# A change to a kernel

A Trainium2 kernel in raw Bass. Each change is traced through the code before it is run; then its result is given, and at the end why.

## The inputs

From the reference program:

~~~python
D_MODEL = 1024
BATCH = 1
SEQ = 128
DEPTH = 1
DEC_BATCH = 1
DEC_SEQ = 512
PAST_LEN = 128
GRID_W = 64
RMS_EPS = 1e-6
S5_WIDTH = D_MODEL // 2
S5_GROUP = 16
S5_GROUPS = S5_WIDTH // S5_GROUP
S5_STATE = 64
HG_HEADS = 4
HG_DK = 128
HG_DV = (D_MODEL // 2) // HG_HEADS
HG_WIDTH = HG_HEADS * HG_DV
HG_KW = HG_HEADS * HG_DK
HG_CHUNK = 64
N_EXPERTS = 16
N_GROUPS = 4
EXPERTS_PER_GROUP = N_EXPERTS // N_GROUPS
TOP_K = 2
D_FF = D_MODEL
MOE_BLOCK = 128
IN_COLS = S5_WIDTH + 3 * HG_KW + 2 * HG_WIDTH + 2 * D_MODEL
IN_SPLITS = (S5_WIDTH, S5_WIDTH + HG_KW, S5_WIDTH + 2 * HG_KW, S5_WIDTH + 3 * HG_KW,
             S5_WIDTH + 3 * HG_KW + HG_WIDTH, S5_WIDTH + 3 * HG_KW + 2 * HG_WIDTH,
             S5_WIDTH + 3 * HG_KW + 2 * HG_WIDTH + D_MODEL)
kernel_name = 'hybrid_s5_hgrn2_moe_diffusion_step'
~~~

The reference program's inputs, by name, type and shape:

~~~text
x_prompt: float32 [1, 128, 1024]
x_sample: float32 [1, 512, 1024]
state_s5_re: float32 [1, 1, 2, 32, 64]
state_s5_im: float32 [1, 1, 2, 32, 64]
state_hg: float32 [1, 1, 2, 4, 128, 128]
c: float32 [1, 1024]
c_ctx: float32 [1024]
w_ada: float32 [1, 1024, 6144]
b_ada: float32 [1, 6144]
norm1_w: float32 [1, 1024]
norm2_w: float32 [1, 1024]
w_in: float32 [1, 1024, 5120]
s5_lam_re: float32 [1, 2, 32, 64]
s5_lam_im: float32 [1, 2, 32, 64]
s5_log_step: float32 [1, 2, 32]
s5_b_re: float32 [1, 32, 64, 16]
s5_b_im: float32 [1, 32, 64, 16]
s5_c_re: float32 [1, 32, 16, 64]
s5_c_im: float32 [1, 32, 16, 64]
s5_d: float32 [1, 32, 16]
s5_w_glu: float32 [1, 512, 512]
s5_b_glu: float32 [1, 512]
hg_lb_logits: float32 [1, 2, 512]
hg_norm_w: float32 [1, 512]
w_br_s5: float32 [1, 512, 1024]
w_br_hg: float32 [1, 512, 1024]
w_out: float32 [1, 1024, 1024]
router_w: float32 [1024, 16]
router_b: float32 [16]
moe_w_gate: float32 [1, 16, 1024, 1024]
moe_w_up: float32 [1, 16, 1024, 1024]
moe_w_down: float32 [1, 16, 1024, 1024]
norm_f_w: float32 [1024]
~~~

## The kernel

This version passes the check below. Parts that the changes do not touch are left out, as marked.

~~~python
import itertools
import numpy as np
import concourse.bass as bass
from concourse import mybir
from contextlib import ExitStack
F32 = mybir.dt.float32
I32 = mybir.dt.int32
U8 = mybir.dt.uint8
ALU = mybir.AluOpType
ACT = mybir.ActivationFunctionType
AX = mybir.AxisListType
P = 128
D = 1024
KD = D // P
SAMPLE = 512
# ... lines 16 to 18 left out
CH = TOK // P
SCH = SAMPLE // P
EPS = 1e-6
BLK = 8
NB = TOK // BLK
# ... lines 24 to 28 left out
KW = (2 * BLK - 1) * GC
TWO_PI = 6.283185307179586
MAGIC = 12582912.0
HEADS = 4
LEVELS = 7
# ... lines 34 to 39 stand in the diff
X_ROWS = (NBLK + 2) * MB
Y_ROWS = NBLK * MB
DFF = 1024
KF = DFF // P
STAGED = 10
# ... lines 45 to 62 left out
CONST = {"ident": (0, 128), "ones": (128, 128), "before": (256, 128), "lower": (384, 16), "eps": (400, 1),
         "select": (402, 2), "ident32": (404, 32)}
CONST_COLS = 448
def hybrid_step(nc, x_t, x_rows, pos_rows, small, const, masks, stream, w_out, norm_f, hg_state, router_w,
                w_gate, w_up, w_down, y_rows, s5_new, hg_new):
    ctx = ExitStack()
    with ctx:
        def sem(name):
            return ctx.enter_context(nc.semaphore(name))
        base = nc.sbuf_base
        base = (base + 63) // 64 * 64
        def at(name, offset, shape, dt=F32):
            return nc.alloc_sbuf_tensor_at(name, shape, dt, offset=base + offset)
# ... lines 76 to 85 left out
        mask = put("masks", [P, SMALL_LEVELS, TILE], U8)
# ... lines 87 to 107 left out
        qs0 = top[0]
# ... lines 109 to 126 left out
        att_d = put("att_diagonal", [P, CH, HEADS, TILE])
# ... lines 128 to 132 left out
        mask_f = at("masks_f32", ff0 + 20480, [P, SMALL_LEVELS, TILE])
        rms = at("rms", qs0, [P, 2, HALF])
# ... lines 135 to 151 left out
        g_hg = at("g_out", qs0, [P, HEADS, TOK])
# ... lines 153 to 156 left out
        merged = at("merged", qs0, [P, KD, TOK])
        gates = at("gates", qs0 + 20480, [P, 2, 2, 2, HALF])
        mtmp = at("merge_tmp", qs0 + 30720, [P, 2, HALF])
        diag = at("row_diag", qs0 + 33280, [P, 2, 512])
        a2_row = at("scale2_row", pool0, [P, 2, D])
        b2_row = at("shift2_row", pool0 + 8192, [P, 2, D])
        wo = at("w_out_sb", pool0 + 30720, [P, KD, D])
        xp = at("x_and_pos", pool0 + 63488, [P, 2, 2, D])
        x2 = at("x2", small_end, [P, CH, D])
        g2_row = at("gate2_row", ring0, [P, 2, D])
        nf_row = at("norm_f_row", ring0 + 8192, [P, D])
        g1_row = at("gate1_row", gone, [P, 2, D])
        h2 = at("h2", qs0 + 20480, [P, CH, D])
        h2_t = [at(f"h2_t{c}", ring0 + 12288 + 4096 * (c % 3), [P, KD, P]) for c in range(CH)]
        zero = at("zero", end, [P, 512])
        pick = at("last_tokens", ring0 + 17408, [P, 2, CH, 2, MB])
        pick0 = at("first_tokens", ring0 + 22528, [P, CH, MB])
        pick_t = at("last_tokens_t", qs0, [P, 2, CH, P])
# ... lines 175 to 183 left out
        rbias = at("router_bias", end + 7168, [P, 2, EXPERTS])
        raw = at("router_raw", end + 7296, [P, CH, EXPERTS])
        part = at("router_parts", end + 7616, [P, 2, P])
        assert end + 7616 + 1024 <= top[0]
        rms2 = at("row_rms", gone + 24 * 320 + 2560 + 320, [P, 8 * CH])
# ... lines 189 to 195 stand in the diff
        silu = at("silu_tmp", qs0 + 8192, [P, 2, 256])
        acts = at("activations", qs0 + 10240, [P, 2, 256])
        y_last = at("y_last", qs0 + 12288, [P, 2, 2, 512])
        got = [at(f"gathered{i}", qs0 + 20480 + i * 4096, [P, D])[:, :] for i in range(4)]
        b_at = SMALL["b_re"][0]
        y_last_rows = y_last[:, :, :, :].rearrange("p u v n -> p (u v n)")
        stage = [at("staged0", end + 4096, [P, D])[:, :], sm[:, b_at:b_at + D], at("staged2", ring0 + 12288, [P, D])[:, :],
                 y_last_rows[:, 0:D], y_last_rows[:, D:2 * D], at("staged5", qs0 + 36864, [P, D])[:, :]] + got
        assert end + 8192 <= top[0] and len(stage) == STAGED and qs0 + 40960 <= end - 23 * 4096
        fin = [at(f"final{i}", pool0 + (10 + i) * 4096, [P, D]) for i in range(CH)]
        fsq = at("final_sq", pool0 + 15 * 4096, [P, D])
        ps = ctx.enter_context(nc.psum_tensor("ps", [P, 8, 512], F32))
        def pair(job):
            n = job % 3
            return ps[:, 2 * n:2 * n + 2, 0:HALF]
        def pair_flat(job):
            n = job % 3
            return ps[:, 2 * n:2 * n + 2, :]
        def bank(job):
            return ps[:, 6 + job % 2, :]
        u_dram = nc.dram_tensor("u_scratch", [4, P, BLK, NB], F32, kind="Internal").ap()
        g_dram = nc.dram_tensor("g_scratch", [GROUPS, GC, BLK, NB], F32, kind="Internal").ap()
        x_sorted = nc.dram_tensor("x_sorted", [X_ROWS, D], F32, kind="Internal").ap()
        y_sorted = nc.dram_tensor("y_sorted", [Y_ROWS, D], F32, kind="Internal").ap()
# ... lines 220 to 233 left out
        gu_in = [sem(f"gu_in{s}") for s in range(KF)]
        dn_in = [sem(f"dn_in{s}") for s in range(KF)]
# ... lines 236 to 241 left out
        gu_done = sem("gu_done")
# ... lines 243 to 260 left out
        hg0_in = sem("hg0_in")
        states_ready = sem("states_ready")
        rw_in = sem("rw_in")
        rw_ready = sem("rw_ready")
# ... lines 265 to 271 stand in the diff
        got_in = [sem(f"got_in{s}") for s in range(CH)]
# ... lines 273 to 279 stand in the diff
        y_last_ready = sem("y_last_ready")
        summed = sem("summed")
        c_ready = sem("c_ready")
        step_ready = sem("step_ready")
# ... lines 284 to 301 left out
        xt_copied = sem("xt_copied")
# ... lines 303 to 342 left out
        ident, ones = con("ident"), con("ones")
# ... lines 344 to 348 left out
        Y_ZERO = (EXPERTS - 2) * MB
# ... lines 350 to 383 left out
        def _(sp):
# ... lines 385 to 390 left out
            with sp.Fori(1, TILES // RING) as i:
                for s in range(RING):
                    sp.wait_ge(tile_used, i * RING + (s - RING + 1))
                    sp.dma_start(ring[:, s, :, :], stream[bass.ds(i * RING + s, 1), :, :, :]
# ... lines 395 to 426 left out
            def next_expert(n, staged):
                b = sp.value_load(rint[0:1, bass.ds(n + START, 1)], min_val=0, max_val=NBLK)
                e = sp.value_load(rint[0:1, bass.ds(n + EXPERT, 1)], min_val=0, max_val=EXPERTS - 1)
# ... lines 430 to 433 left out
            def load_staged(e, s):
                sp.dma_start(stage[s], (w_gate, w_up)[s % 2][bass.ds(e, 1), s // 2, :, :, :]
                             .rearrange("a p k c -> p (a k c)")).then_inc(stage_in[s], 16)
            def load_rest(b, e, staged):
                sp.wait_ge(gu_done, b * KF + (staged // 2 + 1))
                sp.sem_inc(gate_free, 1)
                for f in range(staged // 2, KF):
                    if f > staged // 2:
                        sp.wait_ge(gu_done, b * KF + (f + 1))
                    sp.dma_start(w_slot[3 * f][:, :, :], w_gate[bass.ds(e, 1), f, :, :, :]
                                 .rearrange("a p k c -> p (a k) c")).then_inc(gu_in[f], 16)
                    sp.dma_start(w_slot[3 * f + 1][:, :, :], w_up[bass.ds(e, 1), f, :, :, :]
# ... lines 446 to 450 left out
                for f in range(KF):
                    sp.wait_ge(down_done, b * KF + (f + 1))
                    sp.dma_start(w_slot[3 * f + 2][:, :, :], w_down[bass.ds(e, 1), f, :, :, :]
                                 .rearrange("a p k c -> p (a k) c")).then_inc(dn_in[f], 16)
            sp.wait_ge(act_took, h2_job("L", CH - 1) + 1)
            sp.wait_ge(route_ready, 1)
            first_b = sp.value_load(rint[0:1, START + 1:START + 2], min_val=0, max_val=NBLK)
            second = sp.value_load(rint[0:1, EXPERT + 1:EXPERT + 2], min_val=0, max_val=EXPERTS - 1)
# ... lines 459 to 467 stand in the diff
            with sp.Fori(2, EXPERTS - 1) as n:
                next_expert(n, STAGED)
            with sp.Fori(EXPERTS - 1, EXPERTS) as n:
                next_expert(n, 0)
# ... lines 472 to 485 left out
        def _(pool):
# ... lines 487 to 502 left out
            for r in range(0, X_ROWS, P):
                n = min(P, X_ROWS - r)
                pool.dma_start(x_sorted[r:r + n, :].rearrange("r (h d) -> r h d", h=2), bc(zero[0:n, :], 1, 2))\
# ... lines 506 to 537 left out
            for c in range(CH):
                for j in range(2):
                    pool.indirect_dma_start(out=x_sorted, out_offset=bass.IndirectOffsetOnAxis(ap=dest(c, j), axis=0),
                                            in_=h2[:, c, :], in_offset=None).then_inc(x_scattered, 16)
# ... lines 542 to 544 left out
            with pool.Fori(1, EXPERTS - 1) as n:
                b = pool.value_load(rint[0:1, bass.ds(n + START, 1)], min_val=0, max_val=NBLK)
                for s in range(STAGED):
# ... lines 548 to 550 left out
                    if s % 2 == 0:
                        pool.wait_ge(gu_done, b * KF + (f + 1))
# ... lines 553 to 560 left out
            for c in range(CH):
                if c >= 2:
                    pool.wait_ge(got_used, c - 1)
                for j in range(2):
                    pool.indirect_dma_start(out=got[2 * (c % 2) + j], out_offset=None, in_=y_sorted,
                                            in_offset=bass.IndirectOffsetOnAxis(ap=dest(c, j), axis=0))\
                        .then_inc(got_in[c], 16)
        @block.scalar
        def _(act):
# ... lines 570 to 577 left out
            def take(job, out, func, src=None, **kw):
                act.wait_ge(for_act, job + 1)
                nc.scalar.activation(out, pair(job) if src is None else src, func, **kw).then_inc(act_took, 1)
            def take_rows(job, out, count):
                take(job, out[:, 0:count * P], ACT.Copy, pair_flat(job)[:, 0, 0:count * P])
# ... lines 583 to 592 left out
            nc.scalar.activation(rms[:, :, :], pair(A["ss1"]), ACT.Ln, scale=1.0 / D, bias=eps).then_inc(rms_log, 1)
# ... lines 594 to 606 left out
            def halves(ap):
                return ap.rearrange("p (a t) -> p a t", a=2)
            for m in range(4):
                act.wait_ge(for_act, A["u"] + m + 1)
                for a in range(2):
                    last = nc.scalar.activation(u_perm[:, m, :, a * (NB // 2):(a + 1) * (NB // 2)],
                                                pair(A["u"] + m)[:, a, :].rearrange("p (b s) -> p s b", s=BLK), ACT.Copy)
                last.then_inc(act_took, 1)
            act.wait_ge(mask_ready, 1)
            for c in range(CH):
                take(A["v"] + c, v[:, c, :], ACT.Copy, pair_flat(A["v"] + c)[:, 0, :])
            for n in range(8):
                d, ri, half = n // 4, n // 2 % 2, n % 2
                job = A["gt"] + n
                take(job, gt[d][:, ri, 8 * half:8 * half + 8, :].rearrange("p (a i) c -> p a (i c)", a=2), ACT.Copy,
                     pair_flat(job))
            for n in range(8):
# ... lines 624 to 626 left out
                src = pair(job).rearrange("p a (i b) -> p a i b", b=NB)
                act.wait_ge(for_act, job + 1)
                one = src[:, :, :, 0:SB - 1] if d == 0 else src[:, :, :, SB - 1:0:-1]
                two = src[:, :, :, SB:NB] if d == 0 else src[:, :, :, NB - 1:SB - 1:-1]
                nc.scalar.activation(xh[:, 1:SB, c0:c0 + 8].rearrange("p s (a i) -> p a i s", a=2), one, ACT.Copy)
                nc.scalar.activation(xh[:, SB + 1:NB + 1, c0:c0 + 8].rearrange("p s (a i) -> p a i s", a=2), two,
                                     ACT.Copy).then_inc(act_took, 1)
            for m in range(4):
                take(A["ff"] + m, halves(ff[:, m, :]), ACT.Sigmoid)
            def take_fb(m):
                take(fb_job(m), halves(fb[:, m, :]), ACT.Sigmoid)
            def take_q(m):
                take(q_job(m), halves(q[:, m, :]), ACT.Silu)
# ... lines 640 to 646 left out
            def take_out_gate(i):
                take(mid_job("O", i), halves(g_hg[:, i, :]), ACT.Silu)
# ... lines 649 to 655 left out
            def join(level, pieces):
                half = 1 << level
                for p in pieces:
                    src, to = ((kd[0], k_both), (kd[1], k_both), (qd[0], q_both), (qd[1], q_both))[p]
# ... lines 660 to 663 left out
                    nc.scalar.activation(sides(to[level % 2], half)[side], sides(src, half)[side], ACT.Copy)\
                        .then_inc(both_ready, 1)
            def take_keys(d):
                for n in range(4):
# ... lines 668 to 670 left out
                    take(job, kd_t[:, n, :, :].rearrange("p h d -> p (h d)"), ACT.Copy, pair_flat(job)[:, 0, :])
# ... lines 672 to 743 left out
            def square2(c):
                act.wait_ge(x2_ready, c + 1)
                nc.scalar.activation(h2[:, c, :], x2[:, c, :], ACT.Square, accum_out=rms2[:, c:c + 1])\
                    .then_inc(ss2_sum, 1)
                act.wait_ge(ss2_sum, c + 1)
                nc.scalar.activation(rms2[:, 8 + c:9 + c], rms2[:, c:c + 1], ACT.Sqrt, scale=1.0 / D, bias=eps)\
                    .then_inc(ss2_ready, 1)
            def take_h2(c):
                job = h2_job("T", c)
                act.wait_ge(for_act, job + 1)
                nc.scalar.activation(h2_t[c][:, :, :].rearrange("p (a k) t -> p a k t", a=2),
                                     pair_flat(job).rearrange("p a (k t) -> p a k t", t=P), ACT.Copy)\
                    .then_inc(act_took, 1)
            def take_logit(c):
# ... lines 758 to 760 left out
                take(job, part[:, c % 2, :], ACT.Copy, pair_flat(job)[:, 0, 0:P])
# ... lines 762 to 772 left out
            take_logit(3)
            square2(4)
            take_h2(4)
            take_logit(4)
# ... lines 777 to 800 stand in the diff
            with act.Fori(0, NBLK) as i:
                with act.If(i < last2):
                    for a in range(2):
                        act.wait_ge(gu_done, i * KF + (4 * a + 4))
# ... lines 805 to 812 stand in the diff
                        act.dma_start(y_sorted[bass.ds(i * MB, MB), 512 * half:512 * half + 512],
                                      y_blk[MB * half:MB * half + MB, :]).then_inc(y_stored, 16)
                act.nop()
            for u in range(2):
                for a in range(2):
                    act.wait_ge(gu_done, last2 * KF + (u * KF + 4 * a + 4))
# ... lines 819 to 828 stand in the diff
            nc.scalar.activation(turned[:, 512:1024], ps[:, 5, :], ACT.Copy)
            nc.scalar.activation(turned[:, 1024:1280], ps[:, 6, 0:256], ACT.Copy).then_inc(pick_taken, 1)
            nc.scalar.activation(rms2[:, 32:33], eps, ACT.Sqrt)
            for c in range(CH):
# ... lines 833 to 836 left out
                nc.scalar.activation(rms2[:, 24 + c:25 + c], rms2[:, 16 + c:17 + c], ACT.Sqrt, scale=1.0 / D, bias=eps)\
                    .then_inc(fss_ready, 1)
        @block.vector
        def _(dve):
# ... lines 841 to 853 left out
            def pos_add():
                xs = x_tt[:, :, 0:SAMPLE].rearrange("p k (r c) -> p k r c", c=64)
                row = bc(par("pos_row").rearrange("p (k r) -> p k r", r=8), 3, 64)
                col = bc(par("pos_col").rearrange("p (k c) -> p k c", c=64), 2, 8)
                for k in range(4):
                    vec.tensor_tensor(xs[:, k, :, :], xs[:, k, :, :], row[:, k, :, :], ALU.add)
                    last = vec.tensor_tensor(xs[:, 4 + k, :, :], xs[:, 4 + k, :, :], col[:, k, :, :], ALU.add)
                last.then_inc(x_ready, 1)
            def norm2(c):
# ... lines 863 to 865 left out
                done(vec.scalar_tensor_tensor(h2[:, c, :], x2[:, c, :], rms2[:, 8 + c:9 + c], a2_row[:, cv, :],
                                                    ALU.mult, ALU.mult))
                vec.tensor_tensor(h2[:, c, :], h2[:, c, :], b2_row[:, cv, :], ALU.add).then_inc(h2_ready, 1)
# ... lines 869 to 947 left out
            def vectors(job, j0, count):
                dve.wait_ge(for_dve, job + 1)
                bias = bc(par("b_ada")[:, j0:j0 + count], 2, 2)
                src = bank(job)[:, 0:2 * count].rearrange("p (j v) -> p j v", v=2)
                took(vec.tensor_tensor(mod[:, j0:j0 + count, :], src, bias, ALU.add), job)
# ... lines 953 to 982 left out
            def take_kernels():
                for n in range(4):
                    job = V["k"] + n
                    dve.wait_ge(for_dve, job + 1)
                    src = bank(job).rearrange("p (j d c) -> p j d c", j=2, d=2)
# ... lines 988 to 1032 left out
            vec.nop().then_inc(scan_done, 1)
# ... lines 1034 to 1044 left out
            def gate_s5(m):
                dve.wait_ge(act_took, mid_job("G", m) + 1)
                out = y_s5[:, m, :].rearrange("p (b t) -> p t b", t=BLK)
                src = g_t[:, m, :].rearrange("p (t b) -> p t b", t=BLK)
                gate = sig_glu[:, :, :].rearrange("p a n -> p (a n)").rearrange("p (t b) -> p t b", t=BLK)
                vec.tensor_tensor(out, src, gate, ALU.mult).then_inc(glu_used, 1)
# ... lines 1051 to 1092 left out
            def take_tiles():
                for a, (c0, c1) in enumerate(TILE_CHUNKS):
                    job = att_job(f"N5{a}")
                    dve.wait_ge(for_dve, job + 1)
                    src = compact(job, c1 - c0)
# ... lines 1098 to 1102 left out
            def take_halves():
                for a, (c0, c1) in enumerate(HALF_CHUNKS):
                    job = att_job(f"N6{a}")
                    dve.wait_ge(for_dve, job + 1)
                    src = bank(job)[:, 0:(c1 - c0) * HEADS * 64].rearrange("p (n t) -> p n t", t=64)
# ... lines 1108 to 1112 left out
            def add_states(d):
                for n, c in enumerate(KV_CHUNKS[d]):
                    job = att_job(("KF", "KB")[d] + str(n))
                    dve.wait_ge(for_dve, job + 1)
                    src = bank(job).rearrange("p (h v) -> p h v", h=HEADS)
# ... lines 1118 to 1164 left out
            vec.nop().then_inc(y_s5_ready, 1)
# ... lines 1166 to 1180 left out
            vec.nop().then_inc(dec_ready, 1)
# ... lines 1182 to 1186 left out
            vec.nop().then_inc(att_ready, 1)
# ... lines 1188 to 1194 left out
            vec.nop().then_inc(states_ready, 1)
# ... lines 1196 to 1208 left out
            ROWS = ((g1_row, mod[:, 16:24, :]), (a2_row, scale2[:, :, :]), (b2_row, mod[:, 24:32, :]),
                    (g2_row, mod[:, 40:48, :]))
            def make_diag(n):
                src = ROWS[n // 4][1][:, 4 * (n % 2):4 * (n % 2) + 4, n // 2 % 2]
# ... lines 1213 to 1276 left out
            vec.nop().then_inc(raw_logit, 1)
# ... lines 1278 to 1325 left out
            note(vec.tensor_tensor(pick0[:, :, :], bc(par("count")[:, 0:MB], 1, CH), bc(tile3(N_POS)[:, :, 0], 2, MB),
                                   ALU.is_equal))
            settle()
            vec.tensor_tensor(pick0[:, :, :], pick0[:, :, :], bc(tile3(N_M)[:, :, 0], 2, MB), ALU.mult)\
                .then_inc(pick0_ready, 1)
            cnt, ov, inc, ob, start, after = (rt[:, n, 0:16] for n in (N_CNT, N_OV, N_INC, N_OB, N_START, N_AFTER))
            more = TOK // MB - 1
            over = rcmp[:, 0, 0:EXPERTS * more].rearrange("p (e j) -> p e j", e=EXPERTS)
            done(vec.tensor_scalar(ov, cnt, 1.0 / MB, None, ALU.mult))
# ... lines 1335 to 1351 left out
            done(vec.scalar_tensor_tensor(tile3(N_ROW), bc(start, 1, CH), float(MB), tile3(N_POS), ALU.mult, ALU.add))
# ... lines 1353 to 1378 left out
            done(vec.tensor_scalar(rt[:, N_D5, 10:11], ob[:, 0:1], float(-MB), float(2 * MB), ALU.mult, ALU.add))
            vec.nop().then_inc(route_ready, 1)
            slots = bc(par("count")[:, 0:MB], 1, CH)
            hit1, hit2 = (rcmp[:, j, :].rearrange("p (c t) -> p c t", c=CH) for j in range(2))
            def last_places():
                done(vec.tensor_tensor(rt[:, N_A, 0:10], rt[:, N_D5, 0:10],
                                       rt[:, N_D5, 10:11].broadcast_to((P, 10)), ALU.add))
                note(vec.tensor_scalar(rt[:, N_A, 10:20], rt[:, N_A, 0:10], float(-MB), None, ALU.add))
            def last_hits(u):
                settle()
                note(vec.tensor_tensor(hit1, slots, bc(rt[:, N_A, 10 * u:10 * u + 5], 2, MB), ALU.is_equal))
                done(vec.tensor_tensor(hit2, slots, bc(rt[:, N_A, 10 * u + 5:10 * u + 10], 2, MB), ALU.is_equal))
                note(vec.tensor_tensor(hit1, hit1, bc(rt[:, N_GS, 20:25], 2, MB), ALU.mult))
                note(vec.tensor_tensor(hit2, hit2, bc(rt[:, N_GS, 25:30], 2, MB), ALU.mult))
# ... lines 1393 to 1396 left out
            last2 = dve.value_load(rint[0:1, LAST2:LAST2 + 1], min_val=EXPERTS - 2, max_val=NBLK - 2)
            def add_gathered(n):
# ... lines 1399 to 1401 left out
                row = got[2 * (c % 2) + j]
                if part == 0:
                    dve.wait_ge(got_in[c], 32)
                if part < 2:
                    note(vec.scalar_tensor_tensor(row, row, rt[:, N_GS, 20 + 5 * j + c:21 + 5 * j + c],
# ... lines 1407 to 1409 left out
                note(vec.tensor_tensor(x2[:, c, :], x2[:, c, :], row, ALU.add))
                if part == 3:
                    settle()
                    vec.nop().then_inc(got_used, 1)
            def take_last(u, cv):
                for half in range(2):
                    rows = slice(MB * half, MB * half + MB)
                    last = vec.tensor_tensor(y_last[rows, u, cv, :], ps[rows, 4, :],
                                             g2_row[rows, cv, 512 * half:512 * half + 512], ALU.mult)
# ... lines 1419 to 1424 stand in the diff
                if a == 0:
                    last_places()
                last_hits(a)
# ... lines 1428 to 1433 stand in the diff
            with dve.Fori(1, NBLK) as i:
                with dve.If(i < last2):
# ... lines 1436 to 1441 stand in the diff
                dve.nop()
            added = [0]
            def add_some(count):
                for _ in range(count):
                    add_gathered(added[0])
                    added[0] += 1
            for u, (ahead, beside, behind) in enumerate(((0, 0, 6), (3, 6, 5))):
                add_some(ahead)
                dve.wait_ge(silu_ready, last2 * 2 + (2 * u + 1))
                take_prod(0)
# ... lines 1452 to 1457 stand in the diff
                take_last(u, 1)
                dve.wait_ge(y_last_ready, 2 * u + 2)
                vec.nop().then_inc(y_copied, 1)
            for c in range(CH):
                dve.wait_ge(summed, c + 1)
                vec.tensor_tensor(fin[c][:, :].rearrange("p (a n) -> p a n", a=2), ps[:, 2 * (c % 2):2 * (c % 2) + 2, :],
# ... lines 1464 to 1468 left out
        def _(pe):
            mm = nc.tensor.matmul
# ... lines 1471 to 1486 left out
            def project(job, t, used=1, by_row=False):
                act_bank(job)
                w = tile(t)
                for k in range(KD):
                    if by_row:
                        pe.wait_ge(h_ready, k + 1)
                    for a in range(2):
                        last = mm(pair(job)[:, a, :], w[:, k, :], h_t[:, k, a * HALF:(a + 1) * HALF],
# ... lines 1495 to 1499 left out
            def half_project(job, t, a, used=1):
                act_bank(job)
                w = tile(t)
                for k in range(KD):
                    last = mm(pair(job)[:, a, :], w[:, k, :], h_t[:, k, a * HALF:(a + 1) * HALF], start=(k == 0),
# ... lines 1505 to 1510 left out
            def ada(job, t0, count):
                act_bank(job)
                for j in range(count):
                    w = tile(t0 + j)
                    for k in range(KD):
                        rows = slice(32 * (k % 4), 32 * (k % 4) + 32)
                        last = mm(pair_flat(job)[rows, 0, j * P:(j + 1) * P], csil[:, k, :], w[:, k, :],
# ... lines 1518 to 1522 left out
            def select(job, raw, rows, j0, count):
                pe.wait_ge(act_took, raw + 1)
                for j in range(count):
                    last = mm(bank(job)[:, 2 * (j0 + j):2 * (j0 + j) + 2], rows[:, j * P:(j + 1) * P],
# ... lines 1527 to 1534 left out
            def outputs(c):
                job = V["o"] + c
                dve_bank(job)
                for h in range(HEADS):
                    out = bank(job)[:, h * P:(h + 1) * P]
                    last = mm(out, v[:, c, h * P:(h + 1) * P], att[:, c, h, :], start=True, stop=(c == SCH))
                    if c < SCH:
                        for d in range(2):
                            last = mm(out, st[:, d, c, h, :], qd[d][:, h, c * P:(c + 1) * P], start=False,
                                      stop=(d == 1))
                last.then_inc(for_dve, 1)
            def gate(n, halves=(0, 1)):
                for a in halves:
# ... lines 1548 to 1550 left out
            def square_sums(k0, k1):
                for k in range(k0, k1):
                    for a in range(2):
                        last = mm(pair(A["ss1"])[:, a, :], ones, x_sq[:, k, a * HALF:(a + 1) * HALF], start=(k == 0),
# ... lines 1555 to 1578 left out
            for c in range(CH):
                job = A["v"] + c
                act_bank(job)
                for m in range(4):
                    for k in range(KD):
                        last = mm(pair_flat(job)[:, 0, m * P:(m + 1) * P], h_t[:, k, c * P:(c + 1) * P],
# ... lines 1585 to 1589 left out
            for n in range(8):
# ... lines 1591 to 1594 left out
                for i in range(8):
                    last = nc.tensor.transpose(pair_flat(job)[:, i // 4, (i % 4) * P:(i % 4) * P + P],
                                               gpre[d][:, ri, 8 * half + i, :, :].rearrange("p s c -> p (s c)"), ident)
# ... lines 1598 to 1600 left out
            for n in range(8):
# ... lines 1602 to 1604 left out
                for i in range(8):
                    pr = 8 * half + i
                    for g2 in range(2):
                        last = mm(pair(job)[g2 * STATE:(g2 + 1) * STATE, i // 4, (i % 4) * NB:(i % 4 + 1) * NB],
# ... lines 1609 to 1753 left out
            tile_products("D", k_sum, q)
# ... lines 1755 to 1776 left out
            across("N5", TILE_CHUNKS, TILE)
# ... lines 1778 to 1814 left out
            def spread(n):
# ... lines 1816 to 1818 left out
                mm(bank(job), ones, diag[:, n % 2, :], start=True, stop=True).then_inc(for_dve, 1)
            pe.wait_ge(y_s5_ready, 1)
            for m in range(KD):
                for w in range(2):
# ... lines 1823 to 1828 left out
                    for a in range(2):
                        job = br_job(2 * m + w, a)
                        dve_bank(job)
                        for k in range(4):
                            last = mm(bank(job)[:, 0:HALF], br[:, 4 * w + k, :], y[:, k, a * HALF:(a + 1) * HALF],
# ... lines 1834 to 1841 left out
            pe.nop().then_inc(tile_used, owed[0])
            def turn_h2(c):
# ... lines 1844 to 1846 left out
                for k in range(KD):
                    last = nc.tensor.transpose(pair_flat(job)[:, k // 4, (k % 4) * P:(k % 4 + 1) * P],
                                               x2[:, c, k * P:(k + 1) * P], ident)
                last.then_inc(for_act, 1)
            def logits(c):
# ... lines 1852 to 1855 left out
                for kk in range(2):
                    for g in range(4):
                        last = mm(pair_flat(job)[32 * g:32 * g + 32, 0, 0:P], rw_scaled[:, cv, 2 * g + kk, :],
                                  h2_t[c][:, 2 * g + kk, :], start=(kk == 0), stop=(kk == 1))
                last.then_inc(for_act, 1)
            def sums(c):
# ... lines 1862 to 1864 left out
                mm(bank(job)[:, 0:EXPERTS], part[:, c % 2, :], con("ident32")[:, 0:EXPERTS], start=True, stop=True)\
# ... lines 1866 to 1869 left out
            for k in range(KD):
                last = mm(bank(job)[:, 0:2 * EXPERTS], ones, rw_shift[:, k, :, :].rearrange("p v e -> p (v e)"),
# ... lines 1872 to 1875 left out
            for c in range(CH):
                for half in range(2):
                    job = wo_job(f"W{c}{half}")
                    dve_bank(job)
                    for k in range(KD):
                        last = mm(bank(job), merged[:, k, c * P:(c + 1) * P], wo[:, k, 512 * half:512 * half + 512],
# ... lines 1882 to 1899 left out
            pe.wait_ge(sel_ready, 1)
            job = V["prefix"]
            dve_bank(job)
            mm(bank(job)[:, 0:80], con("before"), rt[:, 5, :], start=True, stop=True)
# ... lines 1904 to 1913 stand in the diff
                    for w in range(2):
                        rows = w_slot[3 * s + w][:, :, :].rearrange("p k c -> p (k c)")
                        for g in range(2):
                            at_col = 512 * k2 + 256 * g
                            last = mm(ps[MB * g:MB * g + MB, 2 * half + w, 0:256], x_blk_t[:, 2 * kp + k2, :],
                                      rows[:, at_col:at_col + 256], start=(kp == 0 and k2 == 0), stop=(kp == 3 and k2 == 1))
                last.then_inc(gu_done, 1)
            def turn_act(a):
                for j in range(2):
                    last = nc.tensor.transpose(ps[:, 5 + 2 * a, j * P:(j + 1) * P], acts[:, a, j * P:(j + 1) * P], ident)
                last.then_inc(act_turned, 1)
            def down(f):
                for half in range(2):
                    last = mm(ps[MB * half:MB * half + MB, 4, :], act_t[:, 4 * (f // 4) + 2 * (f % 2) + f // 2 % 2, :],
                              w_slot[3 * f + 2][:, 4 * half:4 * half + 4, :].rearrange("p k c -> p (k c)"),
# ... lines 1929 to 1941 stand in the diff
                gates(s)
                if s == 4:
                    pe.wait_ge(prod_ready, 1)
                    turn_act(0)
            for f in range(KF):
                if f == 2:
                    pe.wait_ge(prod_ready, 2)
                    turn_act(1)
                if f % 4 == 0:
# ... lines 1951 to 1959 stand in the diff
                with pe.If(i < blocks):
                    e = pe.value_load(rint[0:1, bass.ds(i, 1)], min_val=0, max_val=EXPERTS - 1)
                    pe.wait_ge(xt_copied, i + 1)
                    for s in range(KF):
# ... lines 1964 to 1971 left out
                    for f in range(KF):
                        if f == 2:
                            pe.wait_ge(prod_ready, i * 2 + 2)
                            turn_act(1)
                        if f % 4 == 0:
                            pe.wait_ge(act_ready, i * 2 + (f // 4 + 1))
# ... lines 1978 to 1992 stand in the diff
            last.then_inc(pick_turned, 1)
            pe.wait_ge(pick_taken, 1)
            def add_last(c, u):
                cv = 0 if c < SCH else 1
                pe.wait_ge(y_last_ready, 2 * u + cv + 1)
                for half in range(2):
                    rows = slice(MB * half, MB * half + MB)
                    last = mm(ps[:, 2 * (c % 2) + half, :], pick_t[rows, u, c, :], y_last[rows, u, cv, :],
# ... lines 2001 to 2010 left out
def _tiles(w, n):
    k = w.shape[0] // P
    return w.reshape(k, P, n, P).transpose(2, 1, 0, 3)
def _constants():
# ... lines 2015 to 2018 left out
    cst[:, 384:400] = np.tril(np.ones((EPG, EPG)), -1).reshape(-1)
# ... lines 2020 to 2022 left out
    cst[:, 404:436] = np.tile(np.eye(TILE), (P // TILE, 1))
    masks = np.zeros((P, SMALL_LEVELS, TILE), np.float32)
    s, t = np.arange(P)[:, None] % TILE, np.arange(TILE)[None, :]
# ... lines 2026 to 2029 left out
def _positions():
    quarter = D // 4
# ... lines 2032 to 2036 left out
    row, col = embed(SAMPLE // grid_w), embed(grid_w)
    full = np.concatenate([np.repeat(row, grid_w, axis=0), np.tile(col, (SAMPLE // grid_w, 1))], axis=-1)
    return row, col, full
def kernel(**inputs):
# ... lines 2041 to 2044 left out
    row, col, full = _positions()
    cst, masks = _constants()
    def by_state(x):
        return x.reshape(2, PAIRS, 2, STATE).transpose(2, 3, 0, 1).reshape(P, 32)
    def by_pair(x):
        return x.reshape(PAIRS, 2, STATE, GC).transpose(1, 2, 0, 3).reshape(P, PAIRS * GC)
    small = np.zeros((P, SMALL_COLS), np.float32)
    def fill(name, x):
        at, n = SMALL[name]
# ... lines 2054 to 2061 left out
    h0 = np.stack([by_state(a["state_s5_re"][0, 0]).reshape(P, 2, PAIRS),
                   by_state(a["state_s5_im"][0, 0]).reshape(P, 2, PAIRS)], axis=2)
    fill("h0", h0.reshape(P, SLOT))
    cvec = np.stack([a["c"][0], a["c_ctx"]], axis=1)
    fill("cvec", cvec.reshape(KD, P, 2).transpose(1, 0, 2).reshape(P, 16))
    fill("b_ada", a["b_ada"][0].reshape(48, P).T)
    fill("norm1", a["norm1_w"][0].reshape(KD, P).T)
    fill("norm2", a["norm2_w"][0].reshape(KD, P).T)
    fill("lb_logits", a["hg_lb_logits"][0].reshape(8, P).T)
    fill("hg_norm", a["hg_norm_w"][0].reshape(4, P).T)
    fill("b_glu", a["s5_b_glu"][0].reshape(4, P).T)
    sd = np.zeros((4, 32, 8), np.float32)
    sd[:, :GC, :] = a["s5_d"][0].reshape(4, 4, 2, GC).transpose(1, 3, 0, 2).reshape(4, GC, 8)
    fill("s5_d", sd.reshape(P, 8))
    fill("router_b", a["router_b"][None, :])
    fill("pos_row", row.T.reshape(4, P, 8).transpose(1, 0, 2).reshape(P, 32))
    fill("pos_col", col.T.reshape(4, P, 64).transpose(1, 0, 2).reshape(P, 256))
# ... lines 2079 to 2082 left out
    glu = _tiles(a["s5_w_glu"][0], 4)
    glu = glu.reshape(2, 2, P, 4, P).transpose(0, 2, 1, 3, 4).reshape(2, P, KD, P)
    br = np.concatenate([_tiles(a["w_br_s5"][0], KD), _tiles(a["w_br_hg"][0], KD)], axis=2)
    merge = np.stack([w_in[24:32], br, w_in[32:40]], axis=1).reshape(3 * KD, P, KD, P)
    mid = [ada[16:20], glu[0:1], ada[20:24], glu[1:2], ada[24:32], w_in[20:21], ada[32:36], w_in[21:22], ada[36:40],
# ... lines 2088 to 2094 stand in the diff
        "x_rows": x_all.reshape(CH, P, D),
        "pos_rows": full.reshape(SCH, P, D),
        "small": small,
        "const": cst,
        "masks": masks,
        "stream": stream,
        "w_out": a["w_out"][0].reshape(KD, P, D).transpose(1, 0, 2),
        "norm_f": a["norm_f_w"].reshape(1, D),
        "hg_state": a["state_hg"][0, 0],
        "router_w": a["router_w"].reshape(KD, P, EXPERTS).transpose(1, 0, 2),
        "w_gate": expert_cols(a["moe_w_gate"][0]),
        "w_up": expert_cols(a["moe_w_up"][0]),
        "w_down": a["moe_w_down"][0].reshape(EXPERTS, KF, P, KD, P),
    }
    outs = {"y_rows": (CH, P, D), "s5_new": (P, SLOT), "hg_new": (2, HEADS, P, P)}
# ... lines 2110 to 2119 left out
    y = np.asarray(r.results[0]["out_y_rows"]).reshape(TOK, D)
    s5 = np.asarray(r.results[0]["out_s5_new"]).reshape(2, STATE, 2, 2, PAIRS)
    s5 = s5.transpose(3, 2, 4, 0, 1).reshape(2, 2, GROUPS, STATE)
    hg = np.asarray(r.results[0]["out_hg_new"])
    return (y[SAMPLE:][None], y[:SAMPLE][None], s5[0][None, None], s5[1][None, None], hg[None, None])
~~~

## The check

Each version is built for the chip and then run in the instruction-level simulator with its race detector on. The run must end, and the outputs must be finite and agree with the reference within bounds. A version can fail by a data race, a semaphore race, a deadlock, NaN or inf, wrong values, a read of memory that it has not written, or a refusal by the build. The simulator fills memory that was never written with NaN and refuses most reads of bytes that still belong to an earlier tile.

## Change 1, to the kernel above

~~~diff
--- before.py
+++ after.py
@@ -34,6 +34,8 @@
 SMALL_LEVELS = 5
 TILE = 32
 EXPERTS, EGROUPS, EPG = 16, 4, 4
+FG = 4
+GW = D // FG
 MB = 64
 OVER = (2 * TOK - EXPERTS) // MB
 NBLK = EXPERTS + OVER
@@ -189,7 +191,7 @@
         rw = at("router_w_sb", gone + 24 * 320 + 2560 + 512, [P, KD, EXPERTS])
         assert gone + 24 * 320 + 2560 + 512 + 512 <= small_end
         w_slot = [at(f"expert_w{s}", end - s * 4096, [P, KD, P]) for s in range(3 * KF)]
-        x_blk = at("x_block", qs0, [P, 512])
+        x_blk = at("x_block", qs0, [P, 2, GW])
         x_blk_t = at("x_block_t", qs0 + 2048, [P, KD, MB])
         act_t = at("act_t", qs0 + 4096, [P, KF, MB])
         y_blk = at("y_block", qs0 + 6144, [P, 512])
@@ -265,7 +267,6 @@
         raw_logit = sem("raw_logit")
         x_blk_in = sem("x_blk_in")
         y_copied = sem("y_copied")
-        xt_done = sem("xt_done")
         y_stored = sem("y_stored")
         y_zeroed = sem("y_zeroed")
         blocks_done = sem("blocks_done")
@@ -273,7 +274,6 @@
         pick_ready = sem("pick_ready")
         pick0_ready = sem("pick0_ready")
         picked0 = sem("picked0")
-        picked0_copied = sem("picked0_copied")
         pick_turned = sem("pick_turned")
         pick_taken = sem("pick_taken")
         got_used = sem("got_used")
@@ -459,9 +459,10 @@
             for s in range(STAGED - 5):
                 load_staged(second, s)
             sp.wait_ge(x_scattered, 16 * 2 * CH)
-            sp.wait_ge(xt_done, 1)
-            for g in range(2):
-                sp.dma_start(x_blk[MB * g:MB * g + MB, :], x_sorted[MB:2 * MB, 512 * g:512 * g + 512]).then_inc(x_blk_in, 16)
+            for g in range(FG):
+                sp.dma_start(x_blk[TILE * g:TILE * g + TILE, :, :],
+                             x_sorted[MB:2 * MB, GW * g:GW * g + GW].rearrange("(h t) n -> t h n", h=2)).then_inc(x_blk_in, 16)
+            sp.wait_ge(picked0, 1)
             for s in range(STAGED - 5, STAGED):
                 load_staged(second, s)
             load_rest(first_b, second, STAGED)
@@ -777,24 +778,18 @@
             nc.scalar.activation(rms2[:, 33:34], eps, ACT.Sigmoid)
             act.wait_ge(raw_logit, 1)
             nc.scalar.activation(rt[:, 0, :], raw[:, :, :].rearrange("p c e -> p (c e)"), ACT.Sigmoid).then_inc(logit_in, 1)
-            def copy_x():
-                nc.scalar.activation(x_blk_t[:, :, :].rearrange("p (g j) t -> p g j t", g=2),
-                                     ps[:, 6, :].rearrange("p (j g t) -> p g j t", j=4, g=2), ACT.Copy).then_inc(xt_copied, 1)
             act.wait_ge(zeroed, ZEROED)
             act.wait_ge(y_zeroed, 32)
             act.sem_inc(y_stored, 32)
-            act.wait_ge(picked0, 1)
-            nc.scalar.activation(x_blk[:, :], ps[:, 5, :], ACT.Copy).then_inc(picked0_copied, 1)
-            act.wait_ge(xt_done, 1)
-            copy_x()
             def take_gates(a):
                 nc.scalar.activation(silu[:, a, :], ps[:, 2 * a, 0:256], ACT.Silu).then_inc(silu_ready, 1)
             def copy_act(a):
                 nc.scalar.activation(act_t[:, 4 * a:4 * a + 4, :].rearrange("p f t -> p (f t)"), ps[:, 5 + 2 * a, 0:256],
                                      ACT.Copy).then_inc(act_ready, 1)
             def load_x(row):
-                for g in range(2):
-                    act.dma_start(x_blk[MB * g:MB * g + MB, :], x_sorted[bass.ds(row, MB), 512 * g:512 * g + 512])\
+                for g in range(FG):
+                    act.dma_start(x_blk[TILE * g:TILE * g + TILE, :, :],
+                                  x_sorted[bass.ds(row, MB), GW * g:GW * g + GW].rearrange("(h t) n -> t h n", h=2))\
                         .then_inc(x_blk_in, 16)
             act.wait_ge(route_ready, 1)
             last2 = act.value_load(rint[0:1, LAST2:LAST2 + 1], min_val=EXPERTS - 2, max_val=NBLK - 2)
@@ -805,8 +800,7 @@
                         take_gates(a)
                         act.wait_ge(act_turned, i * 2 + (a + 1))
                         copy_act(a)
-                    act.wait_ge(xt_done, i + 2)
-                    copy_x()
+                    act.wait_ge(xt_copied, i + 2)
                     load_x(i * MB + 2 * MB)
                     act.wait_ge(y_copied, i + 2)
                     for half in range(2):
@@ -819,10 +813,6 @@
                     take_gates(a)
                     act.wait_ge(act_turned, last2 * 2 + (2 * u + a + 1))
                     copy_act(a)
-                act.wait_ge(xt_done, last2 + (u + 2))
-                copy_x()
-                load_x(last2 * MB + (u + 2) * MB)
-            act.wait_ge(x_blk_in, last2 * 32 + 96)
             act.wait_ge(pick_turned, 1)
             turned = pick_t[:, :, :, :].rearrange("p u c t -> p (u c t)")
             nc.scalar.activation(turned[:, 0:512], ps[:, 7, :], ACT.Copy)
@@ -1419,6 +1409,12 @@
                 last.then_inc(y_last_ready, 1)
             def take_prod(a):
                 vec.tensor_tensor(acts[:, a, :], silu[:, a, :], ps[:, 2 * a + 1, 0:256], ALU.mult).then_inc(prod_ready, 1)
+            def turn_x(src):
+                for h in range(2):
+                    last = vec.transpose(x_blk_t[:, :, TILE * h:TILE * h + TILE], src[:, h, :].rearrange("p (k t) -> p k t", k=KD))
+                last.then_inc(xt_copied, 1)
+            dve.wait_ge(picked0, 1)
+            turn_x(ps[:, 5, :].rearrange("p (h n) -> p h n", h=2))
             for a in range(2):
                 dve.wait_ge(silu_ready, a + 1)
                 take_prod(a)
@@ -1428,6 +1424,9 @@
                 last_pick(a)
             settle()
             vec.nop().then_inc(pick_ready, 1)
+            dve.wait_ge(x_blk_in, 16 * FG)
+            dve.wait_ge(gu_done, KF)
+            turn_x(x_blk)
             dve.wait_ge(down_done, KF)
             dve.wait_ge(y_stored, 32)
             vec.tensor_copy(y_blk[:, :], ps[:, 4, :]).then_inc(y_copied, 1)
@@ -1436,6 +1435,9 @@
                     for a in range(2):
                         dve.wait_ge(silu_ready, i * 2 + (a + 1))
                         take_prod(a)
+                    dve.wait_ge(x_blk_in, i * (16 * FG) + 16 * FG)
+                    dve.wait_ge(gu_done, i * KF + KF)
+                    turn_x(x_blk)
                     dve.wait_ge(down_done, i * KF + KF)
                     dve.wait_ge(y_stored, i * 32 + 32)
                     vec.tensor_copy(y_blk[:, :], ps[:, 4, :]).then_inc(y_copied, 1)
@@ -1452,6 +1454,10 @@
                 add_some(beside)
                 dve.wait_ge(silu_ready, last2 * 2 + (2 * u + 2))
                 take_prod(1)
+                if u == 0:
+                    dve.wait_ge(x_blk_in, last2 * (16 * FG) + 16 * FG)
+                    dve.wait_ge(gu_done, last2 * KF + KF)
+                    turn_x(x_blk)
                 add_some(behind)
                 dve.wait_ge(down_done, last2 * KF + (u * KF + KF))
                 take_last(u, 0)
@@ -1904,10 +1910,6 @@
             mm(bank(job)[:, 80:160], ones, rt[:, 5, :], start=True, stop=True).then_inc(for_dve, 1)
             pe.wait_ge(h2_ready, CH)
             pe.wait_ge(pick0_ready, 1)
-            def turn_x():
-                for j in range(4):
-                    last = nc.tensor.transpose(ps[:, 6, j * P:(j + 1) * P], x_blk[:, j * P:(j + 1) * P], ident)
-                last.then_inc(xt_done, 1)
             def gates(s):
                 half, kp = s // 4, s % 4
                 for k2 in range(2):
@@ -1929,13 +1931,12 @@
                               start=(f == 0), stop=(f == KF - 1))
                 last.then_inc(down_done, 1)
             pe.wait_ge(act_took, h2_job("L", CH - 1) + 1)
-            for c in range(CH):
-                for g in range(2):
-                    last = mm(ps[MB * g:MB * g + MB, 5, :], pick0[:, c, :], h2[:, c, 512 * g:512 * g + 512],
-                              start=(c == 0), stop=(c == CH - 1))
+            for h in range(2):
+                for c in range(CH):
+                    for g in range(FG):
+                        last = mm(ps[TILE * g:TILE * g + TILE, 5, GW * h:GW * h + GW], pick0[:, c, TILE * h:TILE * h + TILE],
+                                  h2[:, c, GW * g:GW * g + GW], start=(c == 0), stop=(c == CH - 1))
             last.then_inc(picked0, 1)
-            pe.wait_ge(picked0_copied, 1)
-            turn_x()
             pe.wait_ge(xt_copied, 1)
             for s in range(KF):
                 pe.wait_ge(gu_in[s], 32)
@@ -1951,9 +1952,6 @@
                     pe.wait_ge(act_ready, f // 4 + 1)
                 pe.wait_ge(dn_in[f], 16)
                 down(f)
-                if f == KF - 2:
-                    pe.wait_ge(x_blk_in, 32)
-                    turn_x()
             pe.wait_ge(route_ready, 1)
             blocks = pe.value_load(rint[0:1, TOTAL:TOTAL + 1], min_val=EXPERTS, max_val=NBLK)
             with pe.Fori(1, NBLK) as i:
@@ -1978,15 +1976,9 @@
                         pe.wait_ge(dn_in[f], e * 16 + 16)
                         if f == 0:
                             pe.wait_ge(y_copied, i + 1)
-                        if f == KF // 2:
-                            pe.wait_ge(x_blk_in, i * 32 + 32)
                         down(f)
-                        if f == KF // 2:
-                            turn_x()
                 pe.nop()
             pe.wait_ge(pick_ready, 1)
-            pe.wait_ge(xt_copied, blocks + 1)
-            pe.nop()
             for n in range(2 * CH):
                 last = nc.tensor.transpose(ps[:, (7, 5, 6)[n // 4], (n % 4) * P:(n % 4 + 1) * P],
                                            pick[:, n // CH, n % CH, :, :].rearrange("p a t -> p (a t)"), ident)
@@ -2088,7 +2080,7 @@
            w_in[22:23], ada[40:44], w_in[23:24], ada[44:48]]
     stream = np.concatenate([ada[0:16], w_in[0:4], w_in[16:20], w_in[8:16], w_in[4:8]] + mid + [merge], axis=0)
     def expert_cols(w):
-        halves = w.reshape(EXPERTS, 4, 2, P, 2, 512).transpose(0, 4, 1, 3, 2, 5)
+        halves = w.reshape(EXPERTS, FG, KD, TILE, D).transpose(0, 2, 1, 3, 4).reshape(EXPERTS, 4, 2, P, 2, 512).transpose(0, 4, 1, 3, 2, 5)
         return np.ascontiguousarray(halves).reshape(EXPERTS, KF, P, KD, P)
     ins = {
         "x_t": x_all.T.reshape(KD, P, TOK).transpose(1, 0, 2),
~~~

### Trace

1. Inventory, in the order of the diff.
- Constants: `FG = 4`, `GW = 256`.
- `x_blk` becomes [P, 2, 256], still 2048 bytes at `qs0`.
- `xt_done` and `picked0_copied` go.
- SP: the first load of `x_blk` becomes four DMAs gated by `x_scattered`. A `picked0` wait now precedes staged loads 5 to 9.
- ACT: `copy_x`, the PSUM copy into `x_blk` and the tail loads go. `load_x` makes four DMAs.
- DVE: `turn_x` is added in four places (bank 5 once, `x_blk` three times), incrementing `xt_copied`.
- PE: its `turn_x`, with that function's use of bank 6, goes. The pick matmuls write bank 5 in 32-row tiles.
- PE: the waits on `x_blk_in` and on `xt_copied` at `blocks + 1` go.
- Host: `expert_cols` permutes the contraction rows of gate and up.

2. Layout of block 0. The matmul writes `ps[TILE * g:..., 5, GW * h:...]` from `pick0[:, c, TILE * h:...]` ([128, 32]) and `h2[:, c, GW * g:...]` ([128, 256]). Partition 32g+t, column 256h+n therefore holds token 32h+t, feature 256g+n. The four output starts 0, 32, 64, 96 are legal column tiles, and one output is 256 fp32 within one bank.

3. Does `start=(c == 0)` for h=1 spoil h=0? In quadrant g the order is h=0, c=0..4, then h=1, c=0..4. The Trainium skill's PSUM page says a start clears bits over bank × quadrant and leaves the data. The h=0 group has had all five terms by then, and h=1 uses columns 256..511. Different g are different quadrants. No partial sum is lost.

4. Transposition. `x_blk_t[:, :, TILE * h:TILE * h + TILE]` is [128, 8, 32]; the source after `"p (k t) -> p k t"` is [128, 8, 32]. DVE transposes independent 32×32 blocks. Block (g, k) has rows t and columns j, so the output at partition 32g+j, slot k, column 32h+t is token 32h+t, feature 256g+32k+j. An ordinary full transpose would have been wrong here, but the layout is built for the block form.

5. Host weights. `w.reshape(EXPERTS, FG, KD, TILE, D)` splits a feature as 256g+32k+j. `.transpose(0, 2, 1, 3, 4)` gives k, g, j. The reshape to `4, 2, P` makes k = 2*kp+k2 and p = 32g+j. `gates` contracts `x_blk_t[:, 2 * kp + k2, :]` with that same pair. For g=3, k=5, j=7 both sides give feature 935. Gate and up both pass through `expert_cols`. `w_down` does not, and its contraction is over the DFF order of `act_t`, which is unchanged.

6. DMA shapes. The source `"(h t) n -> t h n"` is [32, 2, 256] and the destination `x_blk[TILE * g:TILE * g + TILE, :, :]` is [32, 2, 256]. Partition is dim 0 alone and the last dim is contiguous (1 KiB). `load_x` has the same shapes. The content matches step 2, so the same `turn_x` serves.

7. Counts of `x_blk_in`. SP adds 4×16 = 64 for block 1. ACT at i adds 64 for block i+2.
- DVE first waits 64, then at i=1 waits 128 (block 2, loaded by ACT at i=0).
- At i=last2-1 it waits 64*last2. At u=0 it waits 64*last2+64, which is block last2+1, loaded at ACT i=last2-1.

Can a later load fill an earlier wait? ACT issues only after `act.wait_ge(xt_copied, i + 2)`, and that increment follows the DVE wait for the previous 64. No two loads are in flight together, so every threshold is a full sum.

8. Counts of `xt_copied`. Block 0 gives 1, block 1 gives 2, loop trip i gives i+2, and u=0 gives last2+2. PE at block i waits i+1; the last block, last2+1, waits last2+2. ACT at i=0 waits 2, at i=last2-1 waits last2+1. All are reachable.

9. Overwrite of `x_blk_t`. DVE waits `gu_done` at KF, i*KF+KF and last2*KF+KF, so PE has finished all eight gate steps of the current block. PE starts the next block's gates only after `xt_copied`. There is one buffer, ordered both ways. `then_inc` sits on the second transpose; the DVE queue is strict FIFO, so the first one precedes it. The two write disjoint columns, with no read between them.

10. Overwrite of `x_blk`. ACT's load follows `xt_copied`, so the DVE reads are done. SP's first load no longer waits for anything on block 0, but block 0 no longer uses `x_blk`. Earlier bytes at `qs0` are `merged`, read by the W matmuls; these feed `x2`, then `h2`, then the scatters. `x_scattered` at 160 stands after them. Is zeroing of `x_sorted` still before SP's read? The scatters must follow zeroing on the pool queue, but that wait is in lines left out, so it stays unseen.

11. `h2` against the staged slots. Slots 5 to 9 lie in qs0+20480..40960, the whole of `h2`. `sp.wait_ge(picked0, 1)` stands before them, and `x_scattered` covers the scatter reads. Slots 0 to 4 are outside `h2`.

12. Bank 5. Before the picks PE waits `act_took` for the last L job. DVE reads after `picked0`. PE waits `xt_copied` 1 before gates, hence before `turn_act(0)` writes bank 5. ACT reads bank 5 only after `act_turned`. No pair is open.

13. Tail. PE transposes picks into banks 7, 5 and 6. `act_ready` was waited for both halves, which frees 5 and 7. Bank 6 has no reader in the expert phase now; its earlier DVE reader precedes `pick_ready`. ACT then writes `pick_t` over `x_blk`, `x_blk_t` and part of `act_t`. PE's wait on `xt_copied` = blocks puts DVE's last `x_blk` read first, and its own gates and downs precede the transposes. The removed `x_blk_in` wait on ACT guarded loads that no longer exist.

14. Cycles. After block 0's products DVE waits for SP's load and for `gu_done` 8. SP needs only the scatters, and PE's gates 4 to 7 do not need DVE's second product. ACT at i=0 waits `xt_copied` 2 after copying both halves; DVE gives it without needing ACT further. PE's `down` needs `act_ready`, not the turn. At i the load awaited was issued in ACT's trip i-1. At u=0 the turn precedes `add_some(6)`, so it does not hang on gathers. No cycle appears.

15. Operand legality. The transpose reads fp32 from PSUM once and from SBUF later, and writes fp32 to SBUF. VectorE may read PSUM, and there is a single tensor input. Both dims are multiples of 32. The Trainium skill does not say whether a three-dimensional fp32 pattern from PSUM is accepted by this instruction; nothing printed forbids it.

16. Weighing. Layout, counts and ordering all agree. The riskiest new access is DVE's rewrite of the single `x_blk_t` while PE is in the same block, closed by `dve.wait_ge(gu_done, i * KF + KF)`. The remaining doubts are the builder's acceptance of the transpose operands and the unseen zeroing wait. The forecast is a pass.

Verdict before the run: it passes the check (chance of passing: 82 in 100).

### Result

The version passed the check.

## Why change 1 passed

A near version failed with a data race:

~~~text
RaceCondition: Single-core race (core 0)
WRITE(staged5_186) without proper synchronization with prior op READ(h2_124) which is PE instruction #2837, but this WRITE is only synchronized with PE instructions through #2800. The current op is SDMA packets on HWDGE queue of SP (qSPDynamicHW) engines 0,1,2,3,4,5,6,7,8,9,10,11,12,13,14,15 (#145 on engine 0).
Prior Instruction I-6547 :  PE Matmult out=[dt.float32@ps_set+2816:[[4096, 32], [1, 256]]] in=[dt.float32@h2_124_set+4096:[[5120, 128], [1, 256]], dt.float32@first_tokens_132_set+288:[[320, 128], [1, 32]]] start_tensor_calc=False stop_tensor_calc=True tile_size=(128, 32) tile_position=(0, 0) 
[cut]
~~~

From that version to this one:

~~~diff
--- before.py
+++ after.py
@@ -463,4 +463,5 @@
                 sp.dma_start(x_blk[TILE * g:TILE * g + TILE, :, :],
                              x_sorted[MB:2 * MB, GW * g:GW * g + GW].rearrange("(h t) n -> t h n", h=2)).then_inc(x_blk_in, 16)
+            sp.wait_ge(picked0, 1)
             for s in range(STAGED - 5, STAGED):
                 load_staged(second, s)
~~~

The change removes SP's `sp.wait_ge(xt_done, 1)`. Before it, that wait protected `h2` through a chain: the pick matmuls raised `picked0`, ACT copied bank 5 and raised `picked0_copied`, and PE turned the block and raised `xt_done`. Staged slots 5 to 9 occupy `qs0 + 20480` to `qs0 + 40960`, exactly the bytes of `h2`. `x_scattered` orders only the scatters' reads, not PE's.

The near version lacks `sp.wait_ge(picked0, 1)`. Its message names the pair. The write is to `staged5`, at `qs0 + 36864`, which is `h2` chunk 4. The read is PE #2837, with `h2` offset 4096, `first_tokens` offset 288 and `ps` offset 2816: c=4, g=0, h=1, among the last pick matmuls. SP was ordered with PE only through #2800. The added line makes SP wait for the increment on the final pick matmul. The Trainium skill's TensorE page says matmuls complete in program order, so that one increment covers all the earlier reads.

The rule that decides comes from the message: a DMA write needs a wait that follows every earlier read of those bytes by compute instructions of other engines, on each such engine. The other new reuses hold as well: `gu_done` guards `x_blk_t`, and `xt_copied` guards `x_blk` and bank 5.

The trace in hindsight. The forecast was right. Step 11 decided it: it found that slots 5 to 9 are the whole of `h2` and closed the overlap with `sp.wait_ge(picked0, 1)`, the very line the near version lacks. Step 16 named `x_blk_t` as the riskiest access instead, though it is also soundly closed. The recounts agree: `x_scattered` 160, `x_blk_in` up to 64*last2+64, `xt_copied` up to last2+2, feature 935. Step 10 left the zeroing order to unseen lines, step 13's earlier bank 6 reader stands partly in left-out lines, and step 15 left the transpose operands open. The result settles these for the builder and simulator only; a chip was not run.

To carry over. When a handshake is removed because its buffer is no longer used, list everything else the wait ordered, here PE's reads of `h2` under staged slots 5 to 9, and find a remaining wait for each reading engine; a wait on the scatters does not cover the matmuls.
